# A change to a kernel

A Trainium2 kernel in raw Bass. Each change is traced through the code before it is run; then its result is given, and at the end why.

## The inputs

From the reference program:

~~~python
D_MODEL = 1024
BATCH = 1
SEQ = 256
DEPTH = 2
CONV_CH = D_MODEL // 2
CONV_WIDTH = 31
SB_HEADS = 8
SB_HEAD_DIM = 64
SB_WIDTH = SB_HEADS * SB_HEAD_DIM
Q_BLOCK = 128
EV_IN = 2 * CONV_CH + 3 * SB_WIDTH
EV_OUT_IN = CONV_CH + SB_WIDTH
LRU_WIDTH = D_MODEL
LRU_BLOCKS = 8
LRU_BLOCK_SIZE = LRU_WIDTH // LRU_BLOCKS
LRU_CONV_WIDTH = 4
LRU_C = 8.0
N_GROUPS = 4
EXPERTS_PER_GROUP = 4
N_EXPERTS = N_GROUPS * EXPERTS_PER_GROUP
TOP_K = 2
GROUP_SCORE_K = 2
D_FF_EXPERT = 512
MOE_BLOCK = 128
N_EVEN = (DEPTH + 1) // 2
N_ODD = DEPTH // 2
EPS = 1e-6
HEAD_DIM = 64
D_ATTN = 512
N_ATTN_HEADS = D_ATTN // HEAD_DIM
D_SGU = 512
N_SGU_GROUPS = 4
SGU_GROUP_DIM = D_SGU // N_SGU_GROUPS
CHUNK = 128
D_MIX = D_ATTN + D_SGU
D_IN = 3 * D_ATTN + 2 * D_SGU
D_FF = 2816
DILATED_PATTERNS = ((128, 1), (512, 4), (2048, 16))
ROPE_THETA = 500000.0
ROPE_DIM = HEAD_DIM // 4
NEG_INF = -1e30
_first_inputs = second_inputs
_narrow_inputs = second_inputs
_drawn_inputs = setup_inputs
def setup_inputs(seed=0):
    out = dict(first_inputs(seed))
    for name, value in second_inputs(seed + 1).items():
        if name != "x":
            out[name + "_2"] = value
    return out
def setup_inputs(seed=0):
    import zlib
    import numpy as np
    out = dict(_drawn_inputs(seed))
    spreads = {}
    factors = {'od_rg_b': 8.0, 'od_ig_b': 3.741}
    for name, (base, spread) in spreads.items():
        noise = np.random.default_rng([zlib.crc32(name.encode()), seed]).standard_normal(out[name].shape)
        drawn = base * np.exp(spread * noise) if base else spread * noise
        out[name] = __import__('jax').numpy.asarray(drawn.astype(out[name].dtype))
    for name, factor in factors.items():
        out[name] = (out[name] * factor).astype(out[name].dtype)
    return out
~~~

## The kernel

This version passes the check below. Parts that the changes do not touch are left out, as marked.

~~~python
from contextlib import ExitStack
import numpy as np
import concourse.bass as bass
from concourse import mybir
F32 = mybir.dt.float32
F32R = mybir.dt.float32r
ALU = mybir.AluOpType
ACT = mybir.ActivationFunctionType
X = mybir.AxisListType.X
T = 256
D = 1024
KC = D // 128
# ... lines 13 to 15 left out
CAP = 128
# ... lines 17 to 51 left out
    for th in range(2):
# ... lines 53 to 71 left out
    def by_cols(name, idx, rows, c0, n, split=True):
# ... lines 73 to 80 left out
        for half in range(2):
# ... lines 82 to 89 left out
    def square(name, idx, c0=0, n=2):
        for half in range(n):
# ... lines 92 to 126 left out
        for half in (0, 1, 4, 2, 3):
# ... lines 128 to 153 left out
        self.nth = {i: m for m, i in enumerate(self.split)}
# ... lines 155 to 158 left out
        self.ahead = self.look_ahead()
# ... lines 160 to 166 left out
    def last(self, name, idx, c0, rows=D, n=512):
# ... lines 168 to 188 left out
def bc(ap, n, axis=1):
    a = ap.unsqueeze(axis)
    shape = list(a.shape)
    shape[axis] = n
# ... lines 193 to 197 left out
def mm(e, o, l, r, start, stop):
    return e.matmul(o, l, r, start=start, stop=stop, skip_group_check=True)
def mm3(e, o, L, R, start, stop):
    mm(e, o, L[0], R[0], start, False)
    mm(e, o, L[0], R[1], False, False)
    return mm(e, o, L[1], R[0], False, stop)
def program(nc, A, out):
    ctx = ExitStack()
    with ctx:
# ... lines 207 to 214 left out
        def S(name):
            name = PLACE.get(name, (name,))[0]
            if name not in sems:
                sems[name] = ctx.enter_context(nc.semaphore("s_" + name))
            return sems[name]
        def V(name, n):
            return S(name), PLACE.get(name, (name, 0))[1] + n
        W = Weights()
# ... lines 223 to 229 left out
        ident, ones, eps = C["ident"], C["ones"], C["eps"]
        xres = sb("xres", 2, D)
        hT = [sb(f"hT{i}", KC, T, dt=F32R) for i in "hl"]
# ... lines 233 to 239 left out
        rows = sb("rows", 4, 128)
# ... lines 241 to 267 left out
        banks = [ctx.enter_context(nc.psum_tensor(f"bank{i}", [128, 512], F32)) for i in range(8)]
# ... lines 269 to 305 left out
        dg = region(9728, 2, 128)
# ... lines 307 to 310 left out
        L = region(7296, 6, 512)
# ... lines 312 to 342 left out
        def x_after(stage):
            out = {}
            for th in range(2):
                for nh in range(2):
# ... lines 347 to 352 left out
                    elif stage.startswith("ffn"):
                        out[th, nh] = S("ffn_x"), 4 * int(stage[3]) + 2 * nh + th + 1
# ... lines 355 to 363 left out
        FFN = [(0, "ffn1"), (0, "ffn2"), (1, "ffn1"), (1, "ffn2")]
        FFN_TURN = (0, 2, 3, 5)
        def ffn_ends(f, g):
            l, pre = FFN[f]
            n = 512 if g < 5 else 256
            down = W.where[pre + "_w_down_2", (l,), g * 512 + (256 if g < 5 else 0), 0]
            return W.last(pre + "_w_gate_2", (l,), g * 512, n=n), W.last(pre + "_w_up_2", (l,), g * 512, n=n), down
# ... lines 371 to 381 left out
        def sync_program(e):
# ... lines 383 to 387 left out
            for i, (key, is_split, k, n) in enumerate(plan):
# ... lines 389 to 391 left out
                if key[0] == "gates":
# ... lines 393 to 398 left out
                t, landed = raws[i % NSLOT], S(f"raw{i % NSLOT}")
                if key[0] == "gates":
# ... lines 401 to 404 left out
                a = A[key[0]]
                for ix in key[1]:
                    a = a[ix]
                r0, c0 = key[2:]
                e.dma_start(shape_of(t, k, n), a[r0:r0 + 128 * k, c0:c0 + n].rearrange("(k p) n -> p k n", p=128)
                            ).then_inc(landed, 16)
            dst = out.rearrange("a (t p) d -> p (a t) d", p=128)
            for th in range(2):
                for nh in range(2):
                    e.wait_ge(S("fin"), 2 * th + nh + 1)
                    h5 = slice(512 * nh, 512 * nh + 512)
                    e.dma_start(dst[:, th, h5], xn[:, th, h5]).then_inc(S("out"), 16)
            e.wait_ge(S("out"), 64)
        def piece(i):
            key, is_split, k, n = plan[i]
            m = W.nth[i]
            return m, raws[i % NSLOT][:, 0:k * n], rounds[m % NHI][:, 0:k * n], rests[i % NSLOT][:, 0:k * n]
# ... lines 422 to 430 stand in the diff
                if j in W.nth:
                    m, raw, hi, lo = piece(j)
# ... lines 433 to 445 stand in the diff
        def mod_copy(e, q, copy):
            e.wait_ge(S("used"), mod_used(q))
            if q >= 2:
                e.wait_ge(S("mod_sum"), q - 1)
            copy(mrow[:, q % 2, :], banks[mod_bank(q)][:, :]).then_inc(S("mod_row"), 1)
        def mod_vector(e, own, q):
# ... lines 452 to 459 left out
            h4 = slice(4 * half, 4 * half + 4)
# ... lines 461 to 516 left out
        def act_program(e):
# ... lines 518 to 531 left out
            def norm_x(j):
                x_rms(j)
                e.wait_ge(S("x_rstd"), j + 1)
                for half in range(2):
                    h5 = slice(512 * half, 512 * half + 512)
                    e.activation(xn[:, 1, h5], xres[:, 1, h5], ACT.Copy, scale=small[:, 7:8]).then_inc(S("norm_xa"), 1)
            def norm_h(j, split):
                scale, shift = norm_scale[j]
                e.wait_ge(S("mod"), norm_mods[j])
                for n in (1, 3):
# ... lines 542 to 545 left out
                    if split:
# ... lines 547 to 549 left out
                        e.activation(hT[0][:, h4, :], hf[:, h4, :], ACT.Copy).then_inc(S("norm_hi"), 1)
            def turn(t):
                scale = turn_scale[t]
                for c in range(KC):
                    e.wait_ge(S("turned"), KC * t + c + 1)
                    e.activation(hT[0][:, c, :], turned_at(t, c), ACT.Copy, scale=scale[:, c:c + 1]).then_inc(S("turn_hi"), 1)
                x_rms(4 + t)
            def start():
# ... lines 558 to 561 left out
                for k, names in enumerate(row_parts):
                    at = 0
                    for name in names:
                        src = flat(name)
                        e.dma_start(rows[at:at + src.shape[0], k, :], src).then_inc(S("rows"), 16)
# ... lines 567 to 578 left out
            def even():
                ev = lambda c0: W.last("ev_in_w", (0,), c0)
                out = lambda r, nh: W.where["ev_out_w", (0,), r, nh * 512]
                def projected(c0, dst, b, sem):
                    act_split(e, ahead, ev(c0))
                    e.wait_ge(S("used"), ev(c0) + 1)
                    for th in range(2):
                        e.activation(dst[:, th, :], banks[b + th][:, :], ACT.Copy).then_inc(sem, 1)
# ... lines 587 to 590 left out
                def turned(g, dst, b):
                    for pr in range(2):
                        e.wait_ge(*V("even_qkT", 2 * g + pr + 1))
                        e.activation(dst[:, pr * 2:pr * 2 + 2, :], two(banks[b + pr][:, :]), ACT.Copy).then_inc(S(f"even_qk{g}"), 1)
# ... lines 595 to 640 left out
                e.activation(catT[0][:, 0:4, :], eu, ACT.Copy).then_inc(S("even_uh"), 1)
# ... lines 642 to 647 left out
            def moe(l):
                e.wait_ge(S("score"), l + 1)
                e.activation(sm(0, 32), banks[0][:, 0:32], ACT.Sigmoid).then_inc(S("gate_score"), 1)
                for i in range(4):
                    th, cs = i // 2, slice(512 * (i % 2), 512 * (i % 2) + 512)
                    e.wait_ge(S("tok_T"), 4 * l + i + 1)
                    e.activation(htok[0][:, th, cs], banks[4 + i][:, :], ACT.Copy).then_inc(S("tok_hi"), 1)
# ... lines 655 to 658 left out
                e.activation(gr[:, :, :, 0], v2(sm(384, 32), 16), ACT.Copy).then_inc(S("gr_hi"), 1)
                def gathered(p, half, bs):
                    for i, b in enumerate(bs):
                        ch = 4 * half + 2 * i
                        e.wait_ge(S("xg"), x_n(l, p, half, i))
                        e.activation(xg[p % 2][0][:, ch:ch + 2, :], two(banks[b][:, :]), ACT.Copy).then_inc(S("xg_hi"), 1)
                def hidden(ex, b):
                    e.wait_ge(S("hid_T"), 16 * l + ex + 1)
                    e.activation(ug[0].rearrange("p f c -> p (f c)"), banks[b][:, 0:4 * CAP], ACT.Copy).then_inc(S("ug_hi"), 1)
                def down(ex):
# ... lines 669 to 724 left out
            def odd():
# ... lines 726 to 730 left out
                od = lambda c0: W.last("od_in_w", (0,), c0)
                for half in range(2):
                    at = od(D + half * 512)
                    act_split(e, ahead, at)
                    e.wait_ge(S("used"), at + 1)
                    for i in range(2):
                        ch = half * 4 + 2 * i
                        e.activation(xb[:, ch:ch + 2, 3:259], two(banks[4 + 2 * half + i][:, :]), ACT.Copy
                                     ).then_inc(S("odd_xb"), 1)
                for half in range(2):
                    at = od(half * 512)
                    act_split(e, ahead, at)
# ... lines 743 to 747 left out
                for i in range(2):
                    e.wait_ge(*V("odd_xc", i + 1))
                    e.activation(catT[0][:, 4 * i:4 * i + 4, :], xc[:, 4 * i:4 * i + 4, :], ACT.Copy).then_inc(S("odd_xch"), 1)
                act_split(e, ahead, W.where["gates",])
# ... lines 752 to 775 left out
                act_split(e, ahead, out(0, 0))
                for i, h4 in enumerate(halves):
                    e.wait_ge(*V(f"odd_y{i}", 1))
                    e.activation(catT[0][:, h4, :], gy[:, h4, :], ACT.Copy).then_inc(S("odd_yh"), 1)
                act_split(e, ahead, out(0, 1))
                act_split(e, ahead, out(512, 0))
                act_split(e, ahead, out(512, 1))
                norm_x(3)
                mod_copy(e, 22, copy)
                mod_copy(e, 23, copy)
                norm_h(3, False)
            def ffn(f):
                turn(FFN_TURN[f])
                for g in range(6):
# ... lines 790 to 795 stand in the diff
                    halves_ = range(2 if g < 5 else 1)
                    for i in halves_:
                        uf = region(7168 + 512 * i, 512)
                        e.wait_ge(S("ffn_a"), u_n(f, g, i))
                        e.activation(uf, uf, ACT.Silu).then_inc(S("ffn_silu"), 1)
                    for i in halves_:
                        uf = region(7168 + 512 * i, 512)
                        e.wait_ge(S("ffn_u"), u_n(f, g, i))
                        e.activation(uT[0][:, g % 2, 2 * i:2 * i + 2, :].rearrange("p f t -> p (f t)"), uf, ACT.Copy
                                     ).then_inc(S("ffn_uh"), 1)
                    if g:
                        act_split(e, ahead, ffn_ends(f, g - 1)[2])
                act_split(e, ahead, down)
            def mixer(l):
# ... lines 810 to 814 left out
                def projected(n, dst, func, b, sem):
                    act_split(e, ahead, win(n))
# ... lines 817 to 820 left out
                def turned(g, dst):
                    for pr in range(2):
                        e.wait_ge(S("mix_qkT"), 4 * l + 2 * g + pr + 1)
                        e.activation(dst[:, pr * 2:pr * 2 + 2, :], two(banks[pr][:, :]), ACT.Copy).then_inc(S("mix_qk"), 1)
# ... lines 825 to 828 left out
                def half_turned(part, among):
                    col = c2[("attn", "sgu")[part]]
                    for cc in range(4):
                        e.wait_ge(S("cat_T"), 8 * l + 4 * (1 - part) + cc + 1)
                        e.activation(catT[0][:, 4 * part + cc, :], banks[among[cc % 2]][:, 0:T], ACT.Copy,
                                     scale=col[:, l * 4 + cc:l * 4 + cc + 1]).then_inc(S("cat_hi"), 1)
                def rest():
                    act_split(e, ahead, win(2) - 1)
                    yield
                    e.wait_ge(S("sgu_c"), l + 1)
                    squares(m_g, sq2, 100, S("sgu_sq"))
                    projected(2, m_v, ACT.Copy, 2, S("mix_v"))
                    yield
                    act_split(e, ahead, win(3) - 1)
                    yield
                    projected(3, m_u, ACT.Gelu, 2, S("mix_u"))
                    yield
                    yield
                    yield
                    e.wait_ge(S("sgu_u"), 2 * l + 2)
                    squares(m_u, sq2, 104, S("on_sq"))
                    yield
                    half_turned(1, (2, 3))
                    yield
                    act_split(e, ahead, W.where["w_out_2", (l,), 512, 0])
                    yield
                    act_split(e, ahead, W.where["w_out_2", (l,), 512, 512])
                    yield
# ... lines 857 to 862 left out
                def turn_p(n):
                    e.wait_ge(S("mix_PT"), 8 * l + n + 1)
                    e.activation(PT[:, n % 4, :], banks[6 + n % 2][:, :], ACT.Copy).then_inc(S("mix_P"), 1)
                projected(0, m_q, ACT.Copy, 4, S("mix_q"))
                projected(1, m_k, ACT.Copy, 6, S("mix_q"))
                e.wait_ge(S("sgu_T"), l + 1)
                e.activation(wsT, banks[4][:, :].rearrange("p (g t) -> p g t", g=4), ACT.Copy).then_inc(S("sgu_w"), 1)
                act_split(e, ahead, win(4) - 1)
# ... lines 871 to 886 left out
                for nh in range(2):
                    act_split(e, ahead, W.where["w_out_2", (l,), 0, nh * 512])
# ... lines 889 to 900 left out
            for th in range(2):
                for nh in range(2):
                    e.wait_ge(S("ffn_x"), 12 + 2 * th + nh + 1)
                    ins = e.activation(xn[:, th, nh * 512:(nh + 1) * 512], quarter(th, nh), ACT.Square,
                                       accum_out=small[:, 2 * th + nh:2 * th + nh + 1])
                ins.then_inc(S("x_sq"), 1)
# ... lines 907 to 914 stand in the diff
                if s2 is None:
                    return e.tensor_scalar(o, a, s1, None, op0)
                return e.tensor_scalar(o, a, s1, s2, op0, op1)
            def stt(o, a, s, b, op0, op1):
                return e.scalar_tensor_tensor(out=o, in0=a, scalar=s, in1=b, op0=op0, op1=op1)
            def mean_square(at, n, of):
# ... lines 921 to 926 left out
            def norm_x(j):
                x_rms(j)
                e.wait_ge(S("x_rstd"), j + 1)
                for half in range(2):
                    h5 = slice(512 * half, 512 * half + 512)
                    ts(xn[:, 0, h5], xres[:, 0, h5], small[:, 6:7], None, ALU.mult).then_inc(S("norm_xv"), 1)
            def norm_h(j, split):
                scale, shift = norm_scale[j]
                e.wait_ge(S("mod"), norm_mods[j])
                for n in (0, 2):
# ... lines 937 to 940 left out
                    if split:
                        h4 = slice(2 * n, 2 * n + 4)
                        e.wait_ge(S("norm_hi"), 2 * (j // 2) + n // 2 + 1)
                        tt(hT[1][:, h4, :], hf[:, h4, :], hT[0][:, h4, :].bitcast(F32), ALU.subtract).then_inc(S("norm_lo"), 1)
            def turn(t):
                scale = turn_scale[t]
                for c in range(KC):
                    if c == 4 and t in (1, 3, 4):
                        ffn_x((1, 3, 4).index(t), 3)
                    if c == 4 and t in (2, 5):
                        mix_last(t // 3)
                    e.wait_ge(S("turn_hi"), KC * t + c + 1)
                    stt(hT[1][:, c, :], turned_at(t, c), scale[:, c:c + 1], hT[0][:, c, :].bitcast(F32),
                        ALU.mult, ALU.subtract).then_inc(S("turn_lo"), 1)
                x_rms(4 + t)
            def ffn_x(f, n):
                j = LAST_DOWN[f][n]
                if n < 3:
                    e.wait_ge(S("ffn_y"), 3 * f + n + 1)
                else:
                    e.wait_ge(S("used"), ffn_ends(f, 5)[2] + 1)
                o = quarter(j // 2, j % 2)
                stt(o, banks[4 + j][:, :], 0.5, o, ALU.mult, ALU.add).then_inc(S("ffn_x"), 1)
# ... lines 964 to 972 left out
            def residual(stage, name, r, gate, mods):
                for nh in range(2):
                    at = W.where[name, (0,), r, nh * 512]
                    split_to(at)
# ... lines 977 to 999 left out
            def even():
# ... lines 1001 to 1059 left out
                for par in range(2):
                    e.wait_ge(*V("even_ln", par + 1))
                    for i in range(3 * par, 3 * par + 3):
# ... lines 1063 to 1065 left out
                        tt(d, d, bc(C["below"], d.shape[1]), ALU.mult).then_inc(S("even_L"), 1)
                mod_vector(e, own, 7)
                conv(2)
                for n, i in enumerate((2, 0, 1, 5, 3, 4)):
                    d = diag(L[:, i, :], i % 3)
                    e.wait_ge(*V("even_R", 3 * (n // 3) + 3))
                    tt(d, diag(banks[i][:, :], i % 3), bc(C["negdiag"], d.shape[1]), ALU.add).then_inc(S("even_d"), 1)
# ... lines 1073 to 1098 left out
                tt(catT[1][:, 0:4, :], eu, catT[0][:, 0:4, :].bitcast(F32), ALU.subtract).then_inc(S("even_ul"), 1)
# ... lines 1100 to 1104 left out
            def moe(l):
# ... lines 1106 to 1158 left out
                tt(gr[:, :, :, 1], v2(em, 16), gr[:, :, :, 0].bitcast(F32), ALU.subtract).then_inc(S("gr_lo"), 1)
                def gathered(p, half, bs):
                    for i, b in enumerate(bs):
                        ch = 4 * half + 2 * i
                        hi, lo = (x[:, ch:ch + 2, :] for x in xg[p % 2])
                        e.wait_ge(S("xg_hi"), x_n(l, p, half, i))
                        tt(lo, two(banks[b][:, :]), hi.bitcast(F32), ALU.subtract).then_inc(S("xg_lo"), 1)
                def hidden(ex, b):
                    hi, lo = (x.rearrange("p f c -> p (f c)") for x in ug)
                    e.wait_ge(S("ug_hi"), 16 * l + ex + 1)
                    tt(lo, banks[b][:, 0:4 * CAP], hi.bitcast(F32), ALU.subtract).then_inc(S("ug_lo"), 1)
                def down(ex):
                    split_to(W.where["ex_w2", (l, ex), 256, 0])
                    for nh in range(2):
                        hi, lo = (x[0:CAP, nh * 512:(nh + 1) * 512] for x in yg)
# ... lines 1174 to 1231 left out
            def odd():
# ... lines 1233 to 1268 left out
                for half in range(2):
                    split_to(od(half * 512))
                for i in range(2):
                    h4 = slice(4 * i, 4 * i + 4)
                    e.wait_ge(*V("odd_xch", i + 1))
                    tt(catT[1][:, h4, :], xc[:, h4, :], catT[0][:, h4, :].bitcast(F32), ALU.subtract).then_inc(S("odd_xcl"), 1)
                split_to(W.where["gates",])
# ... lines 1276 to 1282 left out
                for i, h4 in enumerate(halves):
                    e.wait_ge(*V("odd_tanh", i + 1))
                    for r in (slice(4 * i, 4 * i + 2), slice(4 * i + 2, 4 * i + 4)):
# ... lines 1286 to 1292 left out
                for i, h4 in enumerate(halves):
# ... lines 1294 to 1302 left out
                    tt(catT[1][:, h4, :], gy[:, h4, :], catT[0][:, h4, :].bitcast(F32), ALU.subtract).then_inc(S(f"odd_yl{i}"), 1)
                    split_to(out(0, i))
# ... lines 1305 to 1308 left out
            def ffn(f):
                turn(FFN_TURN[f])
                for g in range(6):
                    gate, up, down = ffn_ends(f, g)
                    split_to(gate)
                    if g == 0:
                        e.wait_ge(S("x_rstd"), 5 + FFN_TURN[f])
                        for th in range(2):
                            ins = ts(dg[:, th, :], ident, small[:, 6 + th:7 + th], None, ALU.mult)
                        ins.then_inc(S("ffn_dg"), 1)
                    split_to(up - 1)
                    halves_ = range(2 if g < 5 else 1)
                    for i in halves_:
# ... lines 1322 to 1324 left out
                        else:
                            e.wait_ge(S("ffn_b0"), 10 * f + 2 * g + 1)
# ... lines 1327 to 1330 left out
                    split_to(up)
                    for i in halves_:
                        uf = region(7168 + 512 * i, 512)
                        e.wait_ge(S("ffn_silu"), u_n(f, g, i))
                        if g == 5 or i:
                            e.wait_ge(S("used"), up + 1)
                        else:
                            e.wait_ge(S("ffn_b0"), 10 * f + 2 * g + 2)
                        own.did(tt(uf, uf, banks[2 + i][:, :], ALU.mult))
                        own.see()
                        tt(uf, uf, rms_row, ALU.mult).then_inc(S("ffn_u"), 1)
                        hi, lo = (x[:, g % 2, 2 * i:2 * i + 2, :].rearrange("p f t -> p (f t)") for x in uT)
                        e.wait_ge(S("ffn_uh"), u_n(f, g, i))
# ... lines 1344 to 1352 stand in the diff
                split_to(win(0))
                split_to(win(1))
                cs = [bc(v2(C[n], 8), 8, 2) for n in ("cos", "sin")]
                for n, src in ((0, m_q), (1, m_k)):
                    hv = src.rearrange("p t (h d) -> p t h d", d=64)
                    x1, x2 = hv[:, :, :, 0:8], hv[:, :, :, 8:16]
                    R = [region(7168 + i * 128, 2, 8, 8) for i in range(4)]
# ... lines 1360 to 1365 left out
                    own.did(tt(x1, R[0], R[1], ALU.subtract))
                    tt(x2, R[2], R[3], ALU.add).then_inc(S("mix_rot"), 1)
                    split_to(win(4) - 1 + n)
                    e.wait_ge(S("mix_rot"), 2 * l + n + 1)
                def rest():
# ... lines 1371 to 1379 left out
                    split_to(win(2) - 1)
                    yield
                    e.wait_ge(S("sgu_sq"), l + 1)
                    mean_square(100, 2, 512).then_inc(S("sgu_ms"), 1)
                    split_to(win(2))
                    yield
# ... lines 1386 to 1393 left out
                    split_to(win(3) - 1)
                    yield
                    split_to(win(3))
                    yield
                    for th in range(2):
                        e.wait_ge(S("sgu_y"), 2 * l + th + 1)
                        e.wait_ge(S("mix_u"), 2 * l + 2)
                        for g in range(4):
                            s_ = slice(g * 128, (g + 1) * 128)
# ... lines 1403 to 1405 left out
                        yield
                    e.wait_ge(S("on_sq"), 2 * l + 1)
                    mean_square(104, 2, 512).then_inc(S("on_ms"), 1)
                    yield
                    half_turned(1, (2, 3))
                    yield
                    for nh in range(2):
                        out_half(1, nh)
                        yield
                def half_turned(part, among):
                    col = c2[("attn", "sgu")[part]]
                    for cc in range(4):
                        hi, lo = pair(catT, slice(None), 4 * part + cc)
                        e.wait_ge(S("cat_hi"), 8 * l + 4 * (1 - part) + cc + 1)
                        stt(lo, banks[among[cc % 2]][:, 0:T], col[:, l * 4 + cc:l * 4 + cc + 1], hi.bitcast(F32),
                            ALU.mult, ALU.subtract).then_inc(S("cat_lo"), 1)
                def out_half(part, nh):
                    at = W.where["w_out_2", (l,), part * 512, nh * 512]
                    split_to(at)
# ... lines 1425 to 1492 left out
            ffn_x(3, 3)
            for th in range(2):
                if th:
                    last_ms(1)
                e.wait_ge(S("x_rstd"), 11 + th)
                e.wait_ge(S("x"), 32)
                for nh in range(2):
                    h5 = slice(512 * nh, 512 * nh + 512)
                    stt(xn[:, th, h5], xres[:, th, h5], small[:, 6 + th:7 + th], region(0, D)[:, h5], ALU.mult, ALU.mult
# ... lines 1502 to 1521 stand in the diff
                for r, i, k, views in pieces(name, idx, D, c0, 512):
                    for th, b in enumerate(bs):
                        for c in range(k):
                            if chunk_ready is not None and th == 0:
                                e.wait_ge(*chunk_ready(r + c))
                            ins = mm3(e, banks[b][:, :], [x[:, r + c, th * 128:(th + 1) * 128] for x in src],
# ... lines 1528 to 1543 stand in the diff
            made, summed = [0], [0]
            def mod_sums(n):
                for q in range(summed[0], n):
                    b, row = banks[sum_bank(q)], mrow[:, q % 2, :]
                    e.wait_ge(S("mod_row"), q + 1)
                    if q in GATES:
                        ins = mm(e, b[:, :], ones, row, True, True)
                    else:
                        for f in range(4):
                            ins = mm(e, b[:, f:f + 1], row[:, f * 128:(f + 1) * 128], ones[:, 0:1], f == 0, True)
                    ins.then_inc(S("mod_sum"), 1)
                summed[0] = max(summed[0], n)
            def mods_to(point):
                for q in range(made[0], UPTO[point]):
# ... lines 1558 to 1563 left out
                    for r, i, k, views in pieces("mod_w", (l,), D, v * D + half * 512, 512):
                        for c in range(k):
                            ins = mm(e, b[32 * c:32 * c + 32, :], cond32[:, r + c, :], views[0][:, c, :], r == 0, r > 0)
# ... lines 1567 to 1576 left out
            def part(name, r0, nh, start, stop):
                i, k, views = take(name, (0,), r0, nh * 512)
                for th in range(2):
                    for c in range(k):
                        ins = mm3(e, banks[4 + 2 * nh + th][:, :], [x[:, r0 // 128 + c, th * 128:(th + 1) * 128] for x in catT],
                                  [x[:, c, :] for x in views], start and c == 0, stop and c == k - 1)
# ... lines 1583 to 1591 left out
            def start():
# ... lines 1593 to 1595 left out
                e.wait_ge(S("rows"), row_dmas)
                for k in range(4):
                    e.transpose(banks[(0, 1, 6, 7)[k]][:, 0:row_n[k]], rows[0:row_n[k], k, :], ident[0:row_n[k], 0:row_n[k]]
# ... lines 1599 to 1603 left out
            def even():
                chan_major("ev_in_w", (0,), 0, 512, (4, 5), lambda c: (S("norm_lo"), c // 4 + 1))
                chan_major("ev_in_w", (0,), 512, 512, (6, 7))
                tok_major(hT, "ev_in_w", (0,), 1024, (0, 1))
                tok_major(hT, "ev_in_w", (0,), 1536, (2, 3))
# ... lines 1609 to 1618 left out
                for r, i, k, views in pieces("ev_in_w", (0,), D, 2048, 512):
                    for th in range(2):
                        for c in range(k):
                            ins = mm3(e, banks[th][:, :], [x[:, r + c, th * 128:(th + 1) * 128] for x in hT],
                                      [x[:, c, :] for x in views], r + c == 0, r + c == KC - 1)
# ... lines 1624 to 1652 left out
                for ch in range(4):
                    b, c0 = banks[ch // 2], (ch % 2) * T
                    e.wait_ge(*V("even_w", 5 + ch // 2))
                    for par in range(2):
                        h = 2 * ch + par
                        r = slice(64 * par, 64 * par + 64)
                        i0, i2 = 3 * par + ch // 2, 3 * par + 2
                        mm(e, b[r, c0:c0 + T], vs[:, 0, h * 64:(h + 1) * 64], L[:, i0, (ch % 2) * T:(ch % 2 + 1) * T],
                           ch % 2 == 0, False)
                        ins = mm(e, b[r, c0 + 128:c0 + T], vs[:, 1, h * 64:(h + 1) * 64], L[:, i2, ch * 128:(ch + 1) * 128],
# ... lines 1663 to 1673 left out
                for c in range(4):
                    ins = mm(e, banks[0][:, 0:T], ones, eu[:, c, :], c == 0, c == 3)
                ins.then_inc(S("even_mean"), 1)
                e.wait_ge(*V("even_usq", 1))
                for c in range(4):
                    ins = mm(e, banks[1][:, 0:T], ones, usq[:, c, :], c == 0, c == 3)
# ... lines 1680 to 1687 left out
            def moe(l):
# ... lines 1689 to 1691 left out
                for th in range(2):
                    for c in range(KC):
                        ins = mm(e, banks[0][:, th * NE:(th + 1) * NE], hf[:, c, th * 128:(th + 1) * 128], rw[:, c, :],
                                 c == 0, c == KC - 1)
# ... lines 1696 to 1708 left out
                mm(e, b[:, 0:16], C["below"], mask[:, 0:16], True, True)
                mm(e, b[:, 16:32], ones, mask[:, 0:16], False, False)
                mm(e, b[:, 16:32], C["below"], mask[:, 16:32], False, True)
                mm(e, b[:, 32:48], ones, mask[:, 0:16], False, False)
                mm(e, b[:, 32:48], ones, mask[:, 16:32], False, True).then_inc(S("counted"), 1)
                def gather(p, half, bs):
                    e.wait_ge(S("hot_pool"), hot_n(l, p))
                    for i, b in enumerate(bs):
                        for c in range(2):
                            ch = 4 * half + 2 * i + c
                            for n in range(2):
                                for th in range(2):
                                    ins = mm(e, banks[b][:, c * 2 * CAP:(c + 1) * 2 * CAP],
# ... lines 1722 to 1724 left out
                def turn_hot(ex):
                    g = G[ex // 2 % 2][:, :, ex % 2 * CAP:(ex % 2 + 1) * CAP]
                    for th in range(2):
                        mm(e, banks[1][0:CAP, 256:258], g[:, th, :], gr[:, th, ex, :], th == 0, th == 1)
                    for th in range(2):
# ... lines 1730 to 1737 stand in the diff
                        ins.then_inc(S("used"), 1)
                        if r == 0:
                            between()
                def turn_hidden(ex, b):
                    e.wait_ge(S("moe_u"), 16 * l + ex + 1)
# ... lines 1743 to 1746 left out
                def down(ex):
                    e.wait_ge(S("ug_lo"), 16 * l + ex + 1)
                    for r in (0, 2):
                        i, k, views = take("ex_w2", (l, ex), r * 128, 0)
                        for nh in range(2):
                            for f in (r, r + 1):
                                ins = mm3(e, banks[2 + nh][0:CAP, :], [x[:, f, :] for x in ug],
                                          [x[:, f - r, nh * 512:(nh + 1) * 512] for x in views], f == 0, f == 3)
# ... lines 1755 to 1757 left out
                def scatter(ex):
# ... lines 1759 to 1762 left out
                    for i in range(4):
                        th, nh = i % 2, i // 2
                        for n in range(2):
                            ins = mm(e, banks[4 + i][:, :], GT[ex % 3][0:CAP, th, :], yg[n][0:CAP, nh * 512:(nh + 1) * 512],
# ... lines 1767 to 1778 left out
                for ex in range(NE):
# ... lines 1780 to 1795 left out
                    if 0 < ex < NE - 1:
                        down(ex - 1)
# ... lines 1798 to 1801 left out
                down(NE - 2)
                turn_hidden(NE - 1, 0)
                scatter(NE - 2)
                down(NE - 1)
                scatter(NE - 1)
                e.wait_ge(S("flag"), l + 1)
                with e.If(e.value_load(flag[0:1, 0:1])):
# ... lines 1809 to 1812 left out
                    for ex in range(NE):
                        if ex:
                            e.wait_ge(S(f"late{l}_u"), 2 * ex)
                        for i in range(4):
                            e.wait_ge(S(f"late{l}_w{i}"), 16 * (2 * ex + 1) if i < 2 else 16 * (ex + 1))
                            for f in range(4):
                                o = banks[2 * (i // 2) + f // 2][:, (f % 2) * T:(f % 2 + 1) * T]
                                for c in range(4):
                                    ins = mm(e, o, w[i][:, c, f * 128:(f + 1) * 128], hf[:, 4 * (i % 2) + c, :],
# ... lines 1822 to 1824 left out
                        for j in range(4):
# ... lines 1826 to 1828 left out
                            for f in range(4):
                                e.wait_ge(S(f"late{l}_w{f // 2}"), 32 * (ex + 1))
                                ins = mm(e, banks[4 + j][:, :], u[:, f, th * 128:(th + 1) * 128],
# ... lines 1832 to 1834 left out
            def odd():
                e.wait_ge(S("moe_xv"), 2)
                for half in range(2):
                    chan_major("od_in_w", (0,), D + half * 512, 512, (4 + 2 * half, 5 + 2 * half),
                               lambda c: (S("norm_lo"), 2 + c // 4 + 1))
                for half in range(2):
                    e.wait_ge(*V("odd_xb", 2 * half + 2))
                    chan_major("od_in_w", (0,), half * 512, 512, (4 + 2 * half, 5 + 2 * half))
                i, k, views = take("gates")
                for ch in range(8):
                    e.wait_ge(*V("odd_xcl", ch // 4 + 1))
                    for n in range(2):
# ... lines 1847 to 1849 left out
                        ins = mm3(e, banks[k % 4][:, 0:T], [x[:, 8 * n + ch, :] for x in views], [x[:, ch, :] for x in catT],
# ... lines 1851 to 1868 left out
            def ffn(f):
                l, pre = FFN[f]
                t = FFN_TURN[f]
                def down(g):
                    nf = 4 if g < 5 else 2
                    e.wait_ge(S("ffn_row"), f + 1)
                    for r in range(0, nf, 2):
                        i, k, views = take(pre + "_w_down_2", (l,), g * 512 + r * 128, 0)
                        e.wait_ge(S("ffn_ul"), u_n(f, g, r // 2))
                        for n, j in enumerate(LAST_DOWN[f] if g == 5 else range(4)):
                            th, nh = j // 2, j % 2
                            if g == 5 and n == 3 and f < 3:
                                turn_half(AFTER_FFN[f], 0)
                            for ff in range(r, r + 2):
                                ins = mm3(e, banks[4 + j][:, :], [x[:, g % 2, ff, th * 128:(th + 1) * 128] for x in uT],
                                          [x[:, ff - r, nh * 512:(nh + 1) * 512] for x in views],
                                          g == 0 and ff == 0, g == 5 and ff == nf - 1)
# ... lines 1886 to 1891 stand in the diff
                        e.wait_ge(S("ffn_a"), u_n(f, g - 1, 1))
# ... lines 1893 to 1908 stand in the diff
            def mixer(l):
                t = 1 + 3 * l
                e.wait_ge(*x_after(BEFORE[4 + t])[0, 1])
                ready = lambda c: (S("turn_lo"), KC * t + c + 1)
                def proj(n, bs, chunk_ready=None):
                    for r, i, k, views in pieces("w_in_2", (l,), D, n * 512, 512):
                        for th, b in enumerate(bs):
                            for c in range(k):
                                if chunk_ready is not None and th == 0:
                                    e.wait_ge(*chunk_ready(r + c))
                                ins = mm3(e, banks[b][:, :], [x[:, r + c, th * 128:(th + 1) * 128] for x in hT],
                                          [x[:, c, :] for x in views], r + c == 0, r + c == KC - 1)
                        ins.then_inc(S("used"), 1)
                        yield
# ... lines 1923 to 1947 left out
                def scores(n):
                    th, par, j = jobs[n]
                    r = slice(64 * par, 64 * par + 64)
# ... lines 1951 to 1954 left out
                    for m in range(2):
                        ins = mm(e, banks[n % 2][:, m * T:(m + 1) * T], m_qT[r, 2 * j + m, th * 128:(th + 1) * 128],
# ... lines 1957 to 1967 left out
                def pv(n):
# ... lines 1969 to 1973 left out
                    for m in range(2):
                        h = 2 * (2 * j + m) + par
                        for kb in range(2):
                            i = m * 2 + kb
                            ins = mm(e, banks[4 + th][:, h * 64:(h + 1) * 64], PT[:, n % 4, i * 128:(i + 1) * 128],
# ... lines 1979 to 1987 left out
                def out_half(part, nh):
                    i, k, views = take("w_out_2", (l,), part * 512, nh * 512)
# ... lines 1990 to 2079 left out
    for n, shape in SHAPES.items():
# ... lines 2081 to 2095 left out
~~~

## The check

Each version is built for the chip and then run in the instruction-level simulator with its race detector on. The run must end, and the outputs must be finite and agree with the reference within bounds. A version can fail by a data race, a semaphore race, a deadlock, NaN or inf, wrong values, a read of memory that it has not written, or a refusal by the build. The simulator fills memory that was never written with NaN and refuses most reads of bytes that still belong to an earlier tile.

## Change 1, to the kernel above

~~~diff
--- before.py
+++ after.py
@@ -422,9 +422,10 @@
         class Ahead:
             def __init__(self):
                 self.n = 0
-            def to(self, i):
-                todo = range(self.n, max(self.n, W.ahead[i]))
-                self.n = max(self.n, W.ahead[i])
+            def to(self, i, less=0):
+                end = max(self.n, W.ahead[i] - less)
+                todo = range(self.n, end)
+                self.n = end
                 return todo
         def act_split(e, ahead, i):
             for j in ahead.to(i):
@@ -433,13 +434,20 @@
                     e.wait_ge(S(f"raw{j % NSLOT}"), W.landed[j])
                     if m >= NHI:
                         e.wait_ge(S("used"), W.split[m - NHI] + 1)
-                    e.activation(hi, raw, ACT.Copy).then_inc(S("hi"), 1)
-        def dve_split(e, ahead, i):
-            for j in ahead.to(i):
+                    half = raw.shape[1] // 2
+                    for h in (slice(0, half), slice(half, 2 * half)):
+                        e.activation(hi[:, h], raw[:, h], ACT.Copy).then_inc(S("hi"), 1)
+        def dve_half(e, j, n):
+            m, raw, hi, lo = piece(j)
+            half = raw.shape[1] // 2
+            h = slice(n * half, (n + 1) * half)
+            e.wait_ge(S("hi"), 2 * m + n + 1)
+            e.tensor_tensor(lo[:, h], raw[:, h], hi[:, h].bitcast(F32), ALU.subtract).then_inc(S("lo"), 1)
+        def dve_split(e, ahead, i, less=0):
+            for j in ahead.to(i, less):
                 if j in W.nth:
-                    m, raw, hi, lo = piece(j)
-                    e.wait_ge(S("hi"), m + 1)
-                    e.tensor_tensor(lo, raw, hi.bitcast(F32), ALU.subtract).then_inc(S("lo"), 1)
+                    dve_half(e, j, 0)
+                    dve_half(e, j, 1)
         def mod_used(q):
             l, v, half = MOD_HALVES[q]
             return W.last("mod_w", (l,), v * D + half * 512) + 1
@@ -790,6 +798,7 @@
                     gate, up, down = ffn_ends(f, g)
                     act_split(e, ahead, gate)
                     if g == 0:
+                        act_split(e, ahead, up - 1)
                         e.wait_ge(S("ffn_spread"), f + 1)
                         e.activation(rms_row, banks[4][:, :], ACT.Copy).then_inc(S("ffn_row"), 1)
                     act_split(e, ahead, up)
@@ -907,8 +916,8 @@
         def dve_program(e):
             ahead = Ahead()
             own = Own(e, S("dve"))
-            def split_to(i):
-                dve_split(e, ahead, i)
+            def split_to(i, less=0):
+                dve_split(e, ahead, i, less)
             def tt(o, a, b, op):
                 return e.tensor_tensor(o, a, b, op)
             def ts(o, a, s1, s2, op0, op1=None):
@@ -1344,9 +1353,13 @@
                         tt(lo, uf, hi.bitcast(F32), ALU.subtract).then_inc(S("ffn_ul"), 1)
                     if g:
                         split_to(ffn_ends(f, g - 1)[2])
-                split_to(down)
-                for n in range(3):
-                    ffn_x(f, n)
+                split_to(down, 1)
+                ffn_x(f, 0)
+                for j in ahead.to(down):
+                    dve_half(e, j, 0)
+                    ffn_x(f, 1)
+                    dve_half(e, j, 1)
+                ffn_x(f, 2)
             def mixer(l):
                 win = lambda n: W.last("w_in_2", (l,), n * 512)
                 turn(1 + 3 * l)
@@ -1502,20 +1515,22 @@
                         ).then_inc(S("fin"), 1)
         def pe_program(e):
             at = [0]
-            def take(*key):
+            def second(i):
+                e.wait_ge(S("lo"), 2 * W.nth[i] + 2)
+            def take(*key, whole=True):
                 i = at[0]
                 at[0] += 1
                 assert plan[i][0] == key, (plan[i][0], key)
                 _, is_split, k, n = plan[i]
                 if is_split:
-                    e.wait_ge(S("lo"), W.nth[i] + 1)
+                    e.wait_ge(S("lo"), 2 * W.nth[i] + (2 if whole else 1))
                     return i, k, [shape_of(rounds[W.nth[i] % NHI], k, n), shape_of(rests[i % NSLOT], k, n)]
                 e.wait_ge(S(f"raw{i % NSLOT}"), W.landed[i])
                 return i, k, [shape_of(raws[i % NSLOT], k, n)]
-            def pieces(name, idx, rows, c0, n):
+            def pieces(name, idx, rows, c0, n, whole=True):
                 kg = min(GRAN // n, rows // 128)
                 for r in range(0, rows // 128, kg):
-                    yield (r, *take(name, idx, r * 128, c0))
+                    yield (r, *take(name, idx, r * 128, c0, whole=whole))
             def tr(o, i):
                 return e.transpose(o, i, ident)
             def tok_major(src, name, idx, c0, bs, chunk_ready=None, first=None):
@@ -1528,16 +1543,19 @@
                                       [x[:, c, :] for x in views], r + c == 0, r + c == KC - 1)
                     ins.then_inc(S("used"), 1)
             def chan_major(name, idx, c0, n, bs, chunk_ready=None, bank0=None, first=None):
-                for r, i, k, views in pieces(name, idx, D, c0, n):
-                    for f in range(n // 128):
-                        o = banks[bs[f // 2]][:, (f % 2) * T:(f % 2 + 1) * T]
-                        for c in range(k):
-                            if chunk_ready is not None and f == 0:
-                                e.wait_ge(*chunk_ready(r + c))
-                            ins = mm3(e, o, [x[:, c, f * 128:(f + 1) * 128] for x in views], [x[:, r + c, :] for x in hT],
-                                      r + c == 0 and f % 2 == 0, r + c == KC - 1)
-                        if bank0 is not None and f == 1 and n > 256 and r + k == KC:
-                            ins.then_inc(bank0, 1)
+                for r, i, k, views in pieces(name, idx, D, c0, n, whole=False):
+                    for h in range(2):
+                        if h:
+                            second(i)
+                        for f in range(n // 128):
+                            o = banks[bs[f // 2]][:, (f % 2) * T:(f % 2 + 1) * T]
+                            for c in range(h * k // 2, (h + 1) * k // 2):
+                                if chunk_ready is not None and f == 0:
+                                    e.wait_ge(*chunk_ready(r + c))
+                                ins = mm3(e, o, [x[:, c, f * 128:(f + 1) * 128] for x in views], [x[:, r + c, :] for x in hT],
+                                          r + c == 0 and f % 2 == 0, r + c == KC - 1)
+                            if bank0 is not None and f == 1 and n > 256 and r + k == KC and h == 1:
+                                ins.then_inc(bank0, 1)
                     ins.then_inc(S("used"), 1)
                     if first is not None and r == 0:
                         first()
@@ -1730,8 +1748,10 @@
                         ins = e.transpose(banks[1][0:CAP, th * 128:(th + 1) * 128].bitcast(F32R), g[:, th, :], identr[:, :])
                     ins.then_inc(S("hot_turned"), 1)
                 def rows_times(name, ex, b, between):
-                    for r, i, k, views in pieces(name, (l, ex), D, 0, 512):
+                    for r, i, k, views in pieces(name, (l, ex), D, 0, 512, whole=False):
                         for c in range(k):
+                            if 2 * c == k:
+                                second(i)
                             ins = mm3(e, banks[b][0:CAP, :],
                                       [x[:, r + c, ex % 2 * CAP:(ex % 2 + 1) * CAP] for x in xg[ex // 2 % 2]],
                                       [x[:, c, :] for x in views], r + c == 0, r + c == KC - 1)
@@ -1886,6 +1906,13 @@
                             if g == 5 and n < 3:
                                 ins.then_inc(S("ffn_y"), 1)
                         ins.then_inc(S("used"), 1)
+                def spread():
+                    e.wait_ge(S("ffn_dg"), f + 1)
+                    for half in range(2):
+                        for th in range(2):
+                            ins = mm(e, banks[4][:, half * T + th * 128:half * T + (th + 1) * 128], ones, dg[:, th, :],
+                                     half + th == 0, True)
+                    ins.then_inc(S("ffn_spread"), 1)
                 for g in range(6):
                     n = 512 if g < 5 else 256
                     if g:
@@ -1893,16 +1920,9 @@
                     chan_major(pre + "_w_gate_2", (l,), g * 512, n, (0, 1),
                                (lambda c: (S("turn_lo"), KC * t + max(c, 1) + 1)) if g == 0 else None, S("ffn_b0"),
                                (lambda: turn_half(t, 1)) if g == 0 else None)
-                    if g == 0:
-                        e.wait_ge(S("ffn_dg"), f + 1)
-                        for half in range(2):
-                            for th in range(2):
-                                ins = mm(e, banks[4][:, half * T + th * 128:half * T + (th + 1) * 128], ones, dg[:, th, :],
-                                         half + th == 0, True)
-                        ins.then_inc(S("ffn_spread"), 1)
-                    else:
+                    if g:
                         e.wait_ge(S("ffn_u"), u_n(f, g - 1, 1))
-                    chan_major(pre + "_w_up_2", (l,), g * 512, n, (2, 3), None, S("ffn_b0"))
+                    chan_major(pre + "_w_up_2", (l,), g * 512, n, (2, 3), None, S("ffn_b0"), None if g else spread)
                     if g:
                         down(g - 1)
                 down(5)
~~~

### Trace

1. The diff, hunk by hunk.
- `Ahead.to` gains `less`, which lowers the end index.
- `act_split` writes `hi` in two halves with one `S("hi")` increment each. `dve_half` writes half of `lo` and increments `S("lo")`. `dve_split` calls it twice.
- ACT `ffn`: `act_split(e, ahead, up - 1)` is placed before the `ffn_spread` wait at g = 0.
- DVE `split_to` gains `less`.
- DVE `ffn` tail: `split_to(down, 1)`, then `ffn_x(f, 0)`, a loop over `ahead.to(down)` containing `ffn_x(f, 1)`, then `ffn_x(f, 2)`.
- PE: `second`, and `take`/`pieces` with `whole`. `lo` thresholds are doubled.
- `chan_major` runs each piece in two halves of its chunks.
- `rows_times` waits for the second half at `2 * c == k`.
- PE `ffn`: the spread into bank 4 moves from after the gate to after the first up piece.

2. Semaphore counts of the split. Piece m makes `hi` 2m+1 and 2m+2, and `dve_half` waits for `2 * m + n + 1`.
- Piece 0: waits 1 and 2. Piece 7: waits 15 and 16.
- PE waits for `2 * W.nth[i] + 2` when whole, or +1 and then +2.

Each semaphore has one printed incrementing engine, and ACT and VectorE queues are strict FIFO by the Trainium skill's PSUM page, so the counts agree. Any wait on these names in the left-out lines cannot be checked.

3. Do the halves of bytes match the halves of chunks? The slice is `k * n` wide and split in the middle. For n = 512, a k = 4 piece gives columns 0..1023 and 1024..2047, which are chunks 0, 1 and 2, 3 if `shape_of` lays k outside n, as the name and its DMA use suggest. `range(h * k // 2, (h + 1) * k // 2)` gives the same chunks, and `2 * c == k` falls at c = 2. Each half is read only after its own `lo` count, and that count follows its `hi`. This matches.

4. Does the new `chan_major` order spoil accumulation in a bank? At r = 0, h = 0: f = 0, c = 0 starts bank `bs[0]`, then f = 1 writes the other 256 columns without start. The bits there were cleared by f = 0, so it overwrites. f = 2 starts `bs[1]`. With h = 1, `r + c` is not 0, so nothing clears again and the rest adds. `ffn_b0` is raised only with `h == 1` on the last piece at f = 1, when bank `bs[0]` is complete. The Trainium skill's PSUM page gives exactly these rules for `first_mm`, so the sums stand.

5. Can the moved spread wait in a circle? PE runs up piece one, then `spread` waits for `ffn_dg`. DVE makes `dg` before `split_to(up - 1)`, without waiting for the spread. ACT now splits for `up - 1` before it waits for `ffn_spread`, so the `hi` halves that piece one needs are issued. `down(0)` still waits for `ffn_row` before it starts bank 4. The path is open.

6. Who executes `ffn_x(f, 1)` now? The lines are:
`split_to(down, 1)`
`ffn_x(f, 0)`
`for j in ahead.to(down):` / `dve_half(e, j, 0)` / `ffn_x(f, 1)` / `dve_half(e, j, 1)`
`ffn_x(f, 2)`.
The call runs once only if exactly one piece remains. With n the DVE's index before the tail and E = `W.ahead[down]`, `split_to(down, 1)` moves it to max(n, E − 1). The loop then has one trip when n < E, and none when n ≥ E. Question: can both cases be met safely for every f?

7. For f = 0, 1, 2 later weight pieces exist, so E can exceed `down + 1`, and the held-back piece can be one that PE takes only after this ffn. Then `ffn_x(f, 0)` needs only `ffn_y`, which PE raises in `down(5)` from the already split piece. That works if n < E; the body of `look_ahead` is left out.

8. For f = 3, the ffn is the last stage: after it DVE runs `ffn_x(3, 3)` and the final norm, and ACT does squares. No printed `take` follows `down(5)` of f = 3. So `down` is the last piece, index N − 1 of a plan of N pieces, and the useful E is N.

First case, n < N before the tail. `split_to(down, 1)` stops at N − 1 and leaves exactly the piece `down` unsplit. `ffn_x(3, 0)` then waits:
`e.wait_ge(S("ffn_y"), 3 * f + n + 1)`, that is 10.
The tenth increment comes from PE's `down(5)` with n = 0, after `take(pre + "_w_down_2", (l,), g * 512 + r * 128, 0)`, which waits for `lo` at `2 * W.nth[i] + 2`. Those two increments are in the loop behind the wait. DVE waits for PE and PE waits for DVE.

9. Second case, n = N already, because `split_to(ffn_ends(f, g - 1)[2])` at g = 5 reached the end. The loop is empty and `ffn_x(3, 1)` is never issued. The count of `S("ffn_x")` is 4 for each of f = 0, 1, 2, giving 12, and 3 for f = 3: 15. ACT waits for `12 + 2 * th + nh + 1`, which is 16 at th = 1, nh = 1. No increment reaches it, `x_sq` is not raised for th = 1 at the end, and the output waits on `fin` are not met.

10. Could a larger `W.ahead` save it? An E above N would make `dve_half` index `plan` past its end through `piece(j)`, since the old `if j in W.nth` guard is absent from this loop. That would stop the build instead. Only pieces planned after the last down could help, and no printed line takes any.

11. Weighing. The halved split, the halved `chan_major` and the moved spread close. The tail of DVE `ffn` at f = 3 does not: with a plan ending at `down`, one case is a cycle between DVE and PE over `lo` and `ffn_y`, the other a missing sixteenth `ffn_x`. Both are certain on every schedule and both end in a hang. The forecast is a deadlock in the last feed-forward stage, with a build error as the smaller alternative.

Verdict before the run: it deadlocks (chance of passing: 6 in 100).

### Result

The version deadlocked.

~~~text
DeadlockException: Deadlock detected!
simulate(): machine quiescent with 10 timeline(s) still parked — deadlock:
  The program has branches, so an instruction said to be still to come may never run.
  Core 0: ACT is stuck at I-4444 (Activation, kernel.py:913): s_ffn_x (Sem189) is 15 and must be >= 16. Everything found on this core that adds to it has run; DVE I-8924 (TensorScalarPtr, kernel.py:928) is the last in program order.
  Core 0: PL is stuck at I-1106 (TensorTensor, kernel.py:523): s_x_ms (Sem115) is 11 and must be >= 12. DVE I-8932 (TensorScalarPtr, kernel.py:926) would add 1, but comes 1 instruction after I-8930, where DVE is stuck.
  Core 0: PE is stuck at I-24966 (EventSemaphore, just after kernel.py:199): barrier_Pool_Activation_PE_DVE_SP_release (Sem97) is 0 and must be >= 1. PL I-24973 (EventSemaphore) would add 4, but comes 4 instructions after I-1106, where PL is stuck.
  Core 0: DVE is stuck at I-8930 (TensorReduce, kernel.py:1502): s_x_sq (Sem134) is 11 and must be >= 12. ACT I-4444 (Activation, kernel.py:913) would add 1, but ACT is stuck at it.
  Core 0: SP is stuck at I-964 (DMACopy, kernel.py:416): s_fin (Sem112) is 2 and must b
~~~

## Trying a fix

Step 9 names this fault. ACT at line 913 finds `s_ffn_x` at 15 and needs 16: `ahead.to(down)` was empty once, so that `ffn_x(f, 1)` was never issued. The call must run once whatever the loop's length, still between the halves when a piece is left.

~~~diff
--- before.py
+++ after.py
@@ -1356,7 +1356,9 @@
                 split_to(down, 1)
                 ffn_x(f, 0)
-                for j in ahead.to(down):
+                todo = ahead.to(down)
+                for j in todo:
                     dve_half(e, j, 0)
-                    ffn_x(f, 1)
+                ffn_x(f, 1)
+                for j in todo:
                     dve_half(e, j, 1)
                 ffn_x(f, 2)
~~~

`split_to(down, 1)` leaves at most one piece, so a tail with one keeps its exact order, and an empty one now issues `ffn_x(f, 1)`. Four updates for each of four f give 16, which releases ACT, then `x_sq`, `x_ms` and `fin`. The count of 15 shows that only one call was missing. The remaining risk is wrong values in the halved splits or the moved spread that the hang hid; the trace's steps 2 to 5 make that small. Chance of passing: 88 in 100.

The patched version passed the check.

The check passed, which confirms that the one lost call was the whole fault that this check finds; the patched version was not run on a chip. The patch cures it: `ffn_x(f, 1)` now stands outside both loops and adds no order. Where a piece is held back, the change's overlap stays. The tail's loops still lack the guard `if j in W.nth`; a held-back piece that is not split would stop the build there.

## Why change 1 failed

The rule is that an increment a later wait counts must be issued whatever the amount of look-ahead work left. It comes from the code's own counts. Before the change `for n in range(3):` / `ffn_x(f, n)` followed a complete `split_to(down)`, so the three updates did not depend on the index. A chip would also hang (not run): the increment is missing from the program, and one quarter of the residual would lack its last addition.

The trace in hindsight. The forecast was right, and step 9 decided it: the loop is empty and the count ends at 15.

Step 8's "leaves exactly the piece `down` unsplit" is a conditional case that did not happen: DVE reached the final norm, past `ffn_x(3, 0)`, so no cycle over `lo` and `ffn_y` formed. Step 11 is false in "Both are certain on every schedule": they exclude each other, and the look-ahead fixed at build picks step 9's. Its "deadlock in the last feed-forward stage" names where the call is lost; the engines park later, in the final norm. Step 9's "the output waits on `fin` are not met" goes too far: the message has `fin` at 2, so only the last two of the four waits cannot be met.

The result settles step 6's question (one trip for f = 0, 1, 2, none for f = 3) and step 10's index doubt, since the build finished. Steps 7 to 9 rested on the left-out `look_ahead`. Step 3 guessed at `shape_of`, which the passing run of the patched version supports.

To carry over. When a change moves a semaphore-raising call into a loop over remaining look-ahead work, count the trips for each call of the routine, above all the last one, where the look-ahead may already be exhausted.
